# A change to a kernel

A Trainium2 kernel in Tile. Each change is traced through the code before it is run; then its result is given, and at the end why.

## The inputs

From the reference program:

~~~python
D_MODEL = 1024
BATCH = 1
SEQ = 2048
DEPTH = 2
CHUNK = 64
N_META = 16
EPS = 1e-6
N_EVEN = (DEPTH + 1) // 2
N_ODD = DEPTH // 2
CONV_W = 4
LRU_WIDTH = D_MODEL
LRU_BLOCKS = 4
LRU_BLOCK = LRU_WIDTH // LRU_BLOCKS
RG_LRU_C = 8.0
SSD_WIDTH = D_MODEL
SSD_HEAD_DIM = 64
SSD_HEADS = SSD_WIDTH // SSD_HEAD_DIM
SSD_GROUPS = 2
SSD_HPG = SSD_HEADS // SSD_GROUPS
SSD_STATE = 128
SSD_CHUNK = CHUNK
SSD_CONV_DIM = SSD_WIDTH + 2 * SSD_GROUPS * SSD_STATE
EVEN_SPLITS = (LRU_WIDTH, 2 * LRU_WIDTH, 2 * LRU_WIDTH + SSD_WIDTH,
               2 * LRU_WIDTH + SSD_WIDTH + SSD_CONV_DIM)
EVEN_IN = 2 * LRU_WIDTH + SSD_WIDTH + SSD_CONV_DIM + SSD_HEADS
EVEN_MIX = LRU_WIDTH + SSD_WIDTH
SB_HEADS = 16
SB_HEAD_DIM = D_MODEL // SB_HEADS
SB_WIDTH = SB_HEADS * SB_HEAD_DIM
SB_BLOCK = 128
ODD_IN = 4 * SB_WIDTH
kernel_name = 'hybrid_rglru_ssd_stickbreaking_meta'
~~~

The reference program's inputs, by name, type and shape:

~~~text
x: float32 [1, 2048, 1024]
meta: float32 [16, 1024]
even_norm: float32 [1, 1024]
even_w_in: float32 [1, 1024, 4624]
lru_conv_w: float32 [1, 4, 1024]
lru_conv_b: float32 [1, 1024]
lru_w_a: float32 [1, 4, 256, 256]
lru_b_a: float32 [1, 1024]
lru_w_x: float32 [1, 4, 256, 256]
lru_b_x: float32 [1, 1024]
lru_lambda: float32 [1, 1024]
ssd_conv_w: float32 [1, 4, 1536]
ssd_conv_b: float32 [1, 1536]
ssd_dt_bias: float32 [1, 16]
ssd_a_log: float32 [1, 16]
ssd_d: float32 [1, 16]
ssd_norm: float32 [1, 1024]
even_w_out: float32 [1, 2048, 1024]
odd_norm: float32 [1, 1024]
odd_w_in: float32 [1, 1024, 4096]
odd_w_out: float32 [1, 1024, 1024]
final_norm: float32 [1024]
~~~

## The kernel

This version passes the check below. Parts that the changes do not touch are left out, as marked.

~~~python
from contextlib import ExitStack
import concourse.bass as bass
import concourse.tile as tile
from concourse import mybir
from concourse.masks import make_identity
from concourse._compat import with_exitstack
F32 = mybir.dt.float32
F32R = mybir.dt.float32r
F16 = mybir.dt.float16
I32 = mybir.dt.int32
AF = mybir.ActivationFunctionType
ALU = mybir.AluOpType
AX = mybir.AxisListType
PSUM = bass.MemoryType.PSUM
DRAM = bass.MemoryType.DRAM
P = 128
D = 1024
KT = 8
NM = 16
SEQ = 2048
L = NM + SEQ
EPS = 1e-6
HEADS = 16
EXP_MASK = 0x7F800000
TILES = [(0, NM)] + [(NM + P * i, P) for i in range(SEQ // P)]
NT = len(TILES)
CHUNKS = [(0, 412), (412, 412), (824, 412), (1236, 412), (1648, 416)]
CW = 416
@with_exitstack
def trunk_kernel(ctx: ExitStack, tc: tile.TileContext, a: dict, out: bass.AP, stop=None):
    nc = tc.nc
    V, S, G, T = nc.vector, nc.scalar, nc.gpsimd, nc.tensor
    def pool(name, bufs=1, side="left", space=None, stack=None):
        kw = dict(name=name, bufs=bufs, reuse_waits="tile")
        if space is not None:
            kw["space"] = space
        if side == "right":
            kw["side"] = "right"
        return (stack or ctx).enter_context(tc.tile_pool(**kw))
# ... lines 40 to 48 left out
    ya_d = dram.tile([2, P, KT, L], F16, name="ya_d")
    xbc_d = dram.tile([P, 12, L], F32, name="xbc_d")
    z_d = dram.tile([L, D], F32, name="z_d")
    ac_d = dram.tile([HEADS, NT, P], F32, name="ac_d")
    h1_d = dram.tile([L, D], F32, name="h1_d")
    o_d = dram.tile([P, KT, SEQ], F32, name="o_d")
    ident = const.tile([P, P], F32, name="ident")
    make_identity(nc, ident)
    ones = const.tile([P, P], F32, name="ones")
    V.memset(ones, 1.0)
    tri = const.tile([P, P], F32, name="tri")
    G.affine_select(out=tri, in_=ones, pattern=[[1, P]], compare_op=ALU.is_ge,
                    fill=0.0, base=0, channel_multiplier=-1)
    nhalf = const.tile([P, 1], F32, name="nhalf")
    V.memset(nhalf, -0.5)
    uh = slab.tile([P, KT, L], F16, name="uh")
    ul = slab.tile([P, KT, L], F16, name="ul")
    def rows(t):
        t0, n = TILES[t]
        return meta if t == 0 else x[0, t0 - NM:t0 - NM + n, :]
    def pow2_floor(dst, src):
        V.tensor_scalar(out=dst, in0=src, scalar1=1e-30, scalar2=None, op0=ALU.max)
        V.tensor_scalar(out=dst.bitcast(I32), in0=dst.bitcast(I32), scalar1=EXP_MASK,
                        scalar2=None, op0=ALU.bitwise_and)
    def rstd_of(ss, n, width, k=1.0):
        r = small.tile([P, 1], F32, name="rstd")
        V.tensor_scalar(out=r[:n], in0=ss[:n], scalar1=1.0 / (width * k * k),
                        scalar2=EPS / (k * k), op0=ALU.mult, op1=ALU.add)
        G.tensor_tensor(out=r[:n], in0=r[:n], in1=nhalf[:n], op=ALU.pow)
        return r
    def scaled_gain(p, src, name):
        row = p.tile([P, D], F32, name=name)
        nc.sync.dma_start(out=row, in_=src.rearrange("(o n) -> o n", o=1).to_broadcast([P, D]))
        m = small.tile([P, 1], F32, name="gm")
        V.tensor_reduce(out=m, in_=row, op=ALU.max, axis=AX.X, apply_absolute_value=True)
        p2 = small.tile([P, 1], F32, name="gp")
        pow2_floor(p2, m)
        r = small.tile([P, 1], F32, name="gr")
        V.reciprocal(out=r, in_=p2)
        V.tensor_scalar(out=row, in0=row, scalar1=r, scalar2=512.0, op0=ALU.mult, op1=ALU.mult)
        inv = const.tile([P, 1], F32, name=name + "_inv")
        V.tensor_scalar(out=inv, in0=p2, scalar1=1.0 / 512.0, scalar2=None, op0=ALU.mult)
        return row, inv
    class WPrep:
        def __init__(self, wp, ps_pool, inv_u, width, groups):
            self.wp, self.ps, self.inv_u, self.width = wp, ps_pool, inv_u, width
            self.groups, self.raws, self.ready = groups, {}, {}
        def load(self, i):
            if i >= len(self.groups):
                return
            src = self.groups[i]
            n = src.shape[1]
            raw = self.wp.tile([P, KT, self.width], F32, name="wraw", bufs=2)
            nc.sync.dma_start(out=raw[:, :, :n], in_=src.rearrange("(k p) c -> p k c", p=P))
            self.raws[i] = raw, n
        def scale(self, i):
            if i >= len(self.groups):
                return
            raw, n = self.raws[i]
            m = small.tile([P, 1], F32, name="wm")
            V.tensor_reduce(out=m, in_=raw[:, :, :n], op=ALU.max, axis=AX.XY, apply_absolute_value=True)
            ps = self.ps.tile([P, 1], F32, name="wps", tag="misc")
            T.matmul(ps, ones, m, start=True, stop=True)
            p2 = small.tile([P, 1], F32, name="wp2")
            pow2_floor(p2, ps)
            s = small.tile([P, 1], F32, name="ws")
            V.reciprocal(out=s, in_=p2)
            V.tensor_scalar(out=s, in0=s, scalar1=16384.0, scalar2=None, op0=ALU.mult)
            c = small.tile([P, 1], F32, name="wc", bufs=4)
# ... lines 118 to 120 left out
        def split(self, i):
            if i >= len(self.groups):
                return
            raw, n = self.raws.pop(i)
            s, c = self.ready[i]
            hi = self.wp.tile([P, KT, self.width], F16, name="whi", bufs=2)
            lo = self.wp.tile([P, KT, self.width], F16, name="wlo", bufs=2)
            S.activation(out=hi[:, :, :n], in_=raw[:, :, :n], func=AF.Copy, scale=s)
            V.scalar_tensor_tensor(out=lo[:, :, :n], in0=raw[:, :, :n], scalar=s, in1=hi[:, :, :n],
                                   op0=ALU.mult, op1=ALU.subtract)
            self.ready[i] = hi, lo, c
        def take(self, i):
            return self.ready.pop(i)
    def mm3(ps, lhs, rhs, nk, start=True, stop=True):
        lh, ll = lhs
        rh, rl = rhs
        for k in range(nk):
            T.matmul(ps, lh(k), rh(k), start=start and k == 0, stop=False)
            T.matmul(ps, lh(k), rl(k), start=False, stop=False)
            T.matmul(ps, ll(k), rh(k), start=False, stop=stop and k == nk - 1)
    def softplus(p, xin, dst, n, rows_=P):
        shape = list(xin.shape)
        t = [p.tile([P] + shape[1:], F32, name=f"sp{n}{i}") for i in range(3)]
        e, s2, q = [v[:rows_] for v in t]
        V.scalar_tensor_tensor(out=e, in0=xin, scalar=-1.0, in1=xin, op0=ALU.mult, op1=ALU.max)
        S.activation(out=e, in_=e, func=AF.Exp, scale=-1.0)
        V.tensor_scalar(out=q, in0=e, scalar1=2.0, scalar2=None, op0=ALU.add)
        V.reciprocal(out=q, in_=q)
        V.tensor_tensor(out=e, in0=e, in1=q, op=ALU.mult)
        V.tensor_tensor(out=s2, in0=e, in1=e, op=ALU.mult)
        V.tensor_scalar(out=q, in0=s2, scalar1=1.0 / 17, scalar2=None, op0=ALU.mult)
        for d in (15, 13, 11, 9, 7, 5, 3):
            V.scalar_tensor_tensor(out=q, in0=q, scalar=1.0 / d, in1=s2, op0=ALU.add, op1=ALU.mult)
        V.scalar_tensor_tensor(out=q, in0=q, scalar=1.0, in1=e, op0=ALU.add, op1=ALU.mult)
        V.tensor_scalar(out=e, in0=xin, scalar1=0.0, scalar2=None, op0=ALU.max)
        V.scalar_tensor_tensor(out=dst, in0=q, scalar=2.0, in1=e, op0=ALU.mult, op1=ALU.add)
    prm = const.tile([P, KT, 9], F32, name="prm")
    scv = const.tile([P, 12, 5], F32, name="scv")
    nsp = const.tile([P, KT], F32, name="nsp")
    psp = const.tile([P, KT], F32, name="psp")
    ysc = const.tile([P, 2 * KT], F32, name="ysc")
    def split_transposed(src, n, hi, lo, k0, c0, ps_pool):
        tr = ps_pool.tile([P, 4, P], F32, name="tr", bufs=2)
        for k in range(4):
            T.transpose(tr[:, k, :n], src[:n, k * P:(k + 1) * P], ident[:n, :n])
        S.activation(out=hi[:, k0:k0 + 4, c0:c0 + n], in_=tr[:, :, :n], func=AF.Copy)
        V.tensor_tensor(out=lo[:, k0:k0 + 4, c0:c0 + n], in0=tr[:, :, :n],
                        in1=hi[:, k0:k0 + 4, c0:c0 + n], op=ALU.subtract)
    def normalise(src, n, grow, junk):
        ss = small.tile([P, 1], F32, name="ss")
        S.activation(out=junk[:n], in_=src[:n], func=AF.Square, accum_out=ss[:n])
        r = rstd_of(ss, n, D)
        V.scalar_tensor_tensor(out=src[:n], in0=src[:n], scalar=r[:n], in1=grow[:n],
                               op0=ALU.mult, op1=ALU.mult)
    groups = []
    for j in range(4):
        groups.append(w_in0[:, 256 * j:256 * j + 256])
        groups.append(w_in0[:, 1024 + 256 * j:1280 + 256 * j])
    groups.append(w_in0[:, 4608:4624])
    for j in range(6):
        groups.append(w_in0[:, 3072 + 256 * j:3328 + 256 * j])
    for j in range(4):
        groups.append(w_in0[:, 2048 + 256 * j:2304 + 256 * j])
    sA = ctx.enter_context(ExitStack())
    wp = pool("wp", stack=sA)
    psA = pool("psA", bufs=1, space=PSUM, stack=sA)
    with ExitStack() as s0:
# ... lines 188 to 190 left out
        prep = WPrep(wp, psA, inv0, 256, groups)
        prep_load, prep_scale, prep_split = prep.load, prep.scale, prep.split
        ready = prep.ready
        for t in range(NT):
            t0, n = TILES[t]
            xt = p0.tile([P, D], F32, name="xt", bufs=4)
# ... lines 197 to 202 left out
            jk = p0.tile([P, D], F16, name="jk", bufs=2)
# ... lines 204 to 207 left out
        pr = p01.tile([9, D], F32, name="pr")
# ... lines 209 to 212 left out
        pq = p01.tile([5, 1536], F32, name="pq")
        nc.sync.dma_start(out=pq[0:4], in_=a["ssd_conv_w"][0])
        nc.sync.dma_start(out=pq[4:5], in_=a["ssd_conv_b"])
        tp = psA.tile([P, KT, 9], F32, name="tp", tag="misc")
        for k in range(KT):
            T.transpose(tp[:, k, :], pr[:, k * P:(k + 1) * P], ident[:9, :9])
        V.tensor_copy(out=prm, in_=tp)
        tq = psA.tile([P, 12, 5], F32, name="tq", tag="misc")
        for k in range(12):
            T.transpose(tq[:, k, :], pq[:, k * P:(k + 1) * P], ident[:5, :5])
        V.tensor_copy(out=scv, in_=tq)
        nl = p01.tile([P, KT], F32, name="nl")
        V.tensor_scalar(out=nl, in0=prm[:, :, 7], scalar1=-1.0, scalar2=None, op0=ALU.mult)
        softplus(p01, nl, psp, "a")
        V.tensor_scalar(out=nsp, in0=psp, scalar1=-8.0, scalar2=None, op0=ALU.mult)
        V.tensor_scalar(out=psp, in0=psp, scalar1=8.0, scalar2=None, op0=ALU.mult)
    bg = []
    def step(n=1):
        for _ in range(n):
            if bg:
                bg.pop(0)()
    def feature_chunk(hi, lo, h, c0, n):
        ps = psA.tile([P, CW], F32, name="acc", bufs=4)
        mm3(ps[:, :n],
            (lambda k: hi[:, k, h * P:(h + 1) * P], lambda k: lo[:, k, h * P:(h + 1) * P]),
            (lambda k: uh[:, k, c0:c0 + n], lambda k: ul[:, k, c0:c0 + n]), KT)
        return ps
    def conv_block(p, ps, c0, n, cvec, wv, bv, wlast, xprev, dst, defer):
        xin = p.tile([P, 3 + CW], F32, name="xin", bufs=3)
        S.activation(out=xin[:, 3:3 + n], in_=ps[:, :n], func=AF.Copy, scale=cvec)
# ... lines 243 to 247 left out
        S.activation(out=dst[:, c0:c0 + n], in_=ps[:, :n], func=AF.Identity, scale=wlast, bias=bv)
# ... lines 249 to 253 left out
    with ExitStack() as sl:
        lr = pool("lr", bufs=1, side="right", stack=sl)
        for j in range(4):
            hi, lo, c = ready.pop(gi)
            lx = []
            for h in range(2):
                kt = 2 * j + h
                wl = small.tile([P, 1], F32, name="wl")
                V.tensor_scalar(out=wl, in0=prm[:, kt, 3:4], scalar1=c, scalar2=None, op0=ALU.mult)
                lxt = lr.tile([P, L], F32, name="lx", bufs=2)
# ... lines 264 to 278 left out
            for nm in ("lru_w_a", "lru_w_x"):
                graw = lr.tile([P, 2, 256], F32, name="graw", bufs=1)
                nc.sync.dma_start(out=graw, in_=a[nm][0, j].rearrange("(k p) c -> p k c", p=P))
                gh = lr.tile([P, 2, 256], F32R, name="gh", bufs=2)
                gl = lr.tile([P, 2, 256], F32R, name="gl", bufs=2)
# ... lines 284 to 286 left out
            R = [lr.tile([P, L], F32, name="R", bufs=2) for _ in range(2)]
            I = [lr.tile([P, L], F32, name="I", bufs=2) for _ in range(2)]
            H = [lr.tile([P, L], F32, name="H", bufs=2) for _ in range(2)]
            for ci, (c0, n) in enumerate(CHUNKS):
                xh = lr.tile([P, 2, CW], F32R, name="xh", bufs=2)
                xl = lr.tile([P, 2, CW], F32R, name="xl", bufs=2)
# ... lines 293 to 296 left out
                for h in range(2):
                    kt = 2 * j + h
                    for w, dst, bi in ((gw[0], R, 5), (gw[1], I, 6)):
                        ps = psA.tile([P, CW], F32, name="acc", bufs=4)
# ... lines 301 to 307 left out
            def chain(h, kt, R, I, H):
                q = lr.tile([P, L // 2], F32, name="q", bufs=1)
# ... lines 310 to 329 left out
            for h in range(2):
                kt = 2 * j + h
                for ci, (c0, n) in enumerate(CHUNKS):
                    ps = feature_chunk(hi, lo, h, c0, n)
                    sg = lr.tile([P, CW], F32, name="sg", bufs=2)
# ... lines 335 to 340 left out
                m = small.tile([P, 1], F32, name="ym")
                V.tensor_reduce(out=m, in_=H[h], op=ALU.max, axis=AX.X, apply_absolute_value=True)
                p2 = small.tile([P, 1], F32, name="yp")
                pow2_floor(p2, m)
                s = small.tile([P, 1], F32, name="ysx")
# ... lines 346 to 355 left out
    V.tensor_scalar(out=ysc[:, KT:], in0=prm[:, :, 8], scalar1=1.0 / 1024.0, scalar2=None, op0=ALU.mult)
    sB = ctx.enter_context(ExitStack())
    dtp = pool("dtp", side="right", stack=sB)
    da = dtp.tile([P, NT, HEADS], F32, name="da")
    dtt = dtp.tile([P, NT, HEADS], F32, name="dtt")
    act = dtp.tile([P, NT, HEADS], F32, name="act")
    eac = dtp.tile([P, NT, HEADS], F32, name="eac")
    ela = dtp.tile([P, NT, HEADS], F32, name="ela")
    dst_ = dtp.tile([P, NT, HEADS], F32, name="dst_")
    dsk = dtp.tile([P, HEADS], F32, name="dsk")
# ... lines 366 to 370 left out
    dps = psA.tile([P, NT, HEADS], F32, name="dps", tag="misc")
# ... lines 372 to 376 left out
    with ExitStack() as sd:
        pd = pool("pd", side="right", stack=sd)
        db = pd.tile([P, HEADS], F32, name="db")
        al = pd.tile([P, HEADS], F32, name="al")
        for dst, nm in ((db, "ssd_dt_bias"), (al, "ssd_a_log"), (dsk, "ssd_d")):
            nc.sync.dma_start(out=dst, in_=a[nm].to_broadcast([P, HEADS]))
        S.activation(out=al, in_=al, func=AF.Exp)
        V.tensor_scalar(out=al, in0=al, scalar1=-1.0, scalar2=None, op0=ALU.mult)
        V.memset(dtt[:, 0, :], 0.0)
        V.memset(da[:, 0, :], 0.0)
        for r0, ts_ in ((NM, slice(0, 1)), (P, slice(1, NT))):
            nn = ts_.stop - ts_.start
            xx = pd.tile([P, nn, HEADS], F32, name="xx%d" % nn)[:r0]
# ... lines 390 to 396 left out
        cps = psA.tile([P, NT * HEADS], F32, name="cps", tag="misc")
        T.matmul(cps, tri, daf, start=True, stop=True)
        lps = psA.tile([P, NT * HEADS], F32, name="lps", tag="misc")
        T.matmul(lps, ones, daf, start=True, stop=True)
        actf = act.rearrange("p t h -> p (t h)")
        V.tensor_copy(out=actf, in_=cps)
        S.activation(out=eac.rearrange("p t h -> p (t h)"), in_=actf, func=AF.Exp)
        S.activation(out=ela.rearrange("p t h -> p (t h)"), in_=lps, func=AF.Exp)
        dsf = dst_.rearrange("p t h -> p (t h)")
        V.tensor_tensor(out=dsf, in0=lps, in1=actf, op=ALU.subtract)
        S.activation(out=dsf, in_=dsf, func=AF.Exp)
        V.tensor_tensor(out=dsf, in0=dsf, in1=dtt.rearrange("p t h -> p (t h)"), op=ALU.mult)
        for q in range(0, NT, 4):
            m = min(4, NT - q)
            aps = psA.tile([HEADS, 4, P], F32, name="aps", tag="misc")
            for i in range(m):
                T.matmul(aps[:, i, :], da[:, q + i, :], tri, start=True, stop=True)
            asb = pd.tile([HEADS, 4, P], F32, name="asb")
# ... lines 415 to 417 left out
    with ExitStack() as sx:
        xb = pool("xb", bufs=1, stack=sx)
        for j in range(6):
            hi, lo, c = ready.pop(gi)
            for h in range(2):
                b = 2 * j + h
                wl = small.tile([P, 1], F32, name="wl")
                V.tensor_scalar(out=wl, in0=scv[:, b, 3:4], scalar1=c, scalar2=None, op0=ALU.mult)
                cv = xb.tile([P, L], F32, name="cv", bufs=2)
# ... lines 427 to 437 left out
        woh = wo.tile([P, 16, D], F16, name="woh")
        wol = wo.tile([P, 16, D], F16, name="wol")
        wmx = small.tile([P, 16], F32, name="wmx")
        def wo_pass1(k):
            wr = xb.tile([P, D], F32, name="wr", bufs=3)
            nc.sync.dma_start(out=wr, in_=w_out0[k * P:(k + 1) * P, :])
            V.tensor_scalar(out=wr, in0=wr, scalar1=ysc[:, k:k + 1], scalar2=None, op0=ALU.mult)
            V.tensor_reduce(out=wmx[:, k:k + 1], in_=wr, op=ALU.max, axis=AX.X, apply_absolute_value=True)
        wst = const.tile([P, 16], F32, name="wst")
        woc = const.tile([P, 1], F32, name="woc")
        def wo_scale():
            m = small.tile([P, 1], F32, name="wm")
            V.tensor_reduce(out=m, in_=wmx, op=ALU.max, axis=AX.X)
            ps = psA.tile([P, 1], F32, name="wps", tag="misc")
            T.matmul(ps, ones, m, start=True, stop=True)
            p2 = small.tile([P, 1], F32, name="wp2")
            pow2_floor(p2, ps)
            s = small.tile([P, 1], F32, name="ws")
            V.reciprocal(out=s, in_=p2)
            V.tensor_scalar(out=wst, in0=ysc, scalar1=s, scalar2=16384.0, op0=ALU.mult, op1=ALU.mult)
            V.tensor_scalar(out=woc, in0=p2, scalar1=1.0 / 16384.0, scalar2=None, op0=ALU.mult)
        def wo_pass2(k):
            wr = xb.tile([P, D], F32, name="wr", bufs=3)
            nc.sync.dma_start(out=wr, in_=w_out0[k * P:(k + 1) * P, :])
            S.activation(out=woh[:, k, :], in_=wr, func=AF.Copy, scale=wst[:, k:k + 1])
            V.scalar_tensor_tensor(out=wol[:, k, :], in0=wr, scalar=wst[:, k:k + 1], in1=woh[:, k, :],
                                   op0=ALU.mult, op1=ALU.subtract)
# ... lines 465 to 467 left out
        for j in range(4):
            hi, lo, c = ready.pop(gi)
            for t in range(NT):
                t0, n = TILES[t]
                ps = psA.tile([P, CW], F32, name="acc", bufs=4)
# ... lines 473 to 475 left out
                zt = xb.tile([P, 256], F32, name="zt", bufs=3)
# ... lines 477 to 487 left out
    with ExitStack() as sb:
# ... lines 489 to 493 left out
        for g in range(2):
            st = pb1.tile([P, 512], F32, name="st%d" % g)
            V.memset(st, 0.0)
            stt.append(st)
        def bc(ap, n, m):
            return ap[:n].unsqueeze(2).to_broadcast([n, m, 64])
        def v3(ap):
            return ap.rearrange("p (h d) -> p h d", d=64)
        B = {}
        def loads_a(t):
            t0, n = TILES[t]
            b = B[t] = {}
            b["xs"] = pb.tile([P, 12, P], F32, name="xs", bufs=2)
            nc.sync.dma_start(out=b["xs"][:, :, :n], in_=xbc_d[:, :, t0:t0 + n])
            b["acr"] = []
            for g in range(4):
                acr = pb.tile([P, 4, P], F32, name="acr", bufs=5)
                nc.sync.dma_start(out=acr[:n, :, :n],
                                  in_=ac_d[4 * g:4 * g + 4, t, :n].unsqueeze(0).to_broadcast([n, 4, n]))
                b["acr"].append(acr)
        def load_z(t):
            t0, n = TILES[t]
            b = B[t]
            b["sz"] = pb.tile([P, D], F32, name="sz", bufs=1)
            nc.sync.dma_start(out=b["sz"][:n], in_=z_d[t0:t0 + n, :])
        def load_y(t):
            t0, n = TILES[t]
            b = B[t]
            b["ya"] = pb.tile([P, 2, KT, P], F16, name="ya", bufs=1)
            nc.sync.dma_start(out=b["ya"][:, 0, :, :n], in_=ya_d[0, :, :, t0:t0 + n])
            nc.sync.dma_start(out=b["ya"][:, 1, :, :n], in_=ya_d[1, :, :, t0:t0 + n])
        def load_h(t):
            t0, n = TILES[t]
            b = B[t]
            b["h"] = pb.tile([P, D], F32, name="h", bufs=1)
            nc.sync.dma_start(out=b["h"][:n], in_=rows(t))
        def s1(t):
# ... lines 531 to 533 left out
            gps = qb.tile([P, 2, P], F32, name="gps", tag="gb")
            for g in range(2):
                T.matmul(gps[:n, g, :n], xs[:, 8 + g, :n], xs[:, 10 + g, :n], start=True, stop=True)
            gm = pb1.tile([P, 2, P], F32, name="gmk")
            V.tensor_tensor(out=gm[:n, :, :n], in0=gps[:n, :, :n],
                            in1=tri[:n, :n].unsqueeze(1).to_broadcast([n, 2, n]), op=ALU.mult)
            bps = qb.tile([P, 2, P], F32, name="bps", tag="gb")
            for g in range(2):
                T.transpose(bps[:n, g, :], xs[:, 8 + g, :n], ident)
            bt = b["bt"] = pb1.tile([P, 2, P], F32, name="bt")
            S.activation(out=bt[:n], in_=bps[:n], func=AF.Copy)
            X = b["X"] = pb1.tile([P, D], F32, name="X")
            for k0 in (0, 4):
                xps = qb.tile([P, 512], F32, name="tr", bufs=2)
                for k in range(4):
                    T.transpose(xps[:n, k * P:(k + 1) * P], xs[:, k0 + k, :n], ident)
                S.activation(out=X[:n, k0 * P:k0 * P + 512], in_=xps[:n], func=AF.Copy)
            xd = b["xd"] = pb1.tile([P, D], F32, name="xd")
            xe = b["xe"] = pb1.tile([P, D], F32, name="xe")
# ... lines 553 to 555 left out
            for g in range(4):
                acr = b["acr"][g]
                for e in range(4):
                    hh = 4 * g + e
                    V.tensor_scalar(out=acr[:n, e, :n], in0=acr[:n, e, :n], scalar1=act[:n, t, hh:hh + 1],
                                    scalar2=0.0, op0=ALU.subtract, op1=ALU.min)
                S.activation(out=acr[:n, :, :n], in_=acr[:n, :, :n], func=AF.Exp)
                V.tensor_tensor(out=acr[:n, :, :n], in0=acr[:n, :, :n],
                                in1=gm[:n, g // 2, :n].unsqueeze(1).to_broadcast([n, 4, n]), op=ALU.mult)
            b["y"] = pb1.tile([P, D], F32, name="y")
        def s2(t, g):
            t0, n = TILES[t]
            b = B[t]
            gs = slice(512 * g, 512 * g + 512)
            hs = slice(8 * g, 8 * g + 8)
            st = stt[g]
            yo = qb.tile([P, 512], F32, name="sac", bufs=3)
            T.matmul(yo[:n], b["xs"][:, 10 + g, :n], st, start=True, stop=True)
            yd = qb.tile([P, 512], F32, name="sac", bufs=3)
            for e in range(8):
                T.matmul(yd[:n, 64 * e:64 * e + 64], b["acr"][2 * g + e // 4][:n, e % 4, :n],
                         b["xd"][:n, 512 * g + 64 * e:512 * g + 64 * e + 64], start=True, stop=True)
            dsp = qb.tile([P, 512], F32, name="sac", bufs=3)
            T.matmul(dsp, b["bt"][:n, g, :], b["xe"][:n, gs], start=True, stop=True)
            y = b["y"][:n, gs]
            G.tensor_tensor(out=v3(st), in0=v3(st), in1=bc(ela[:, t, hs], P, 8), op=ALU.mult)
            V.tensor_tensor(out=v3(y), in0=v3(yo[:n]), in1=bc(eac[:, t, hs], n, 8), op=ALU.mult)
            V.tensor_tensor(out=y, in0=y, in1=yd[:n], op=ALU.add)
            V.tensor_tensor(out=st, in0=st, in1=dsp, op=ALU.add)
            V.tensor_tensor(out=y, in0=y, in1=b["X"][:n, gs], op=ALU.add)
            V.tensor_tensor(out=y, in0=y, in1=b["sz"][:n, gs], op=ALU.mult)
            ss = small.tile([P, 1], F32, name="ssb")
            S.activation(out=b["xd"][:n, gs], in_=y, func=AF.Square, accum_out=ss[:n])
            r = rstd_of(ss, n, 512, 1024.0)
            S.activation(out=y, in_=y, func=AF.Copy, scale=r[:n])
        def s3(t):
            t0, n = TILES[t]
            b = B[t]
            b["yb"] = pb1.tile([P, 2, KT, P], F16, name="yb")
            for k0 in (0, 4):
                split_transposed(b["y"][:, k0 * P:k0 * P + 512], n, b["yb"][:, 0], b["yb"][:, 1], k0, 0, qb)
        def o_part(t, part):
            t0, n = TILES[t]
            b = B[t]
            if part == 0:
                b["ops"] = [qb.tile([P, 512], F32, name="ops%d" % h) for h in range(2)]
            y = b["ya"] if part == 0 else b["yb"]
            for h in range(2):
                hs = slice(512 * h, 512 * h + 512)
                mm3(b["ops"][h][:n],
                    (lambda k: y[:, 0, k, :n], lambda k: y[:, 1, k, :n]),
                    (lambda k: woh[:, 8 * part + k, hs], lambda k: wol[:, 8 * part + k, hs]),
                    KT, start=part == 0, stop=part == 1)
        def o_done(t):
            t0, n = TILES[t]
            b = B[t]
            h1 = b["h"]
            for h in range(2):
                hs = slice(512 * h, 512 * h + 512)
                V.scalar_tensor_tensor(out=h1[:n, hs], in0=b["ops"][h][:n], scalar=woc[:n], in1=h1[:n, hs],
                                       op0=ALU.mult, op1=ALU.add)
            nc.sync.dma_start(out=h1_d[t0:t0 + n, :], in_=h1[:n])
            normalise(h1, n, g1row, pb1.tile([P, D], F16, name="jkb"))
        def u_part(t):
            t0, n = TILES[t]
            for k0 in (0, 4):
                split_transposed(B[t]["h"][:, k0 * P:k0 * P + 512], n, uh, ul, k0, t0, qb)
            del B[t]
        loads_a(0)
# ... lines 625 to 649 left out
    if stop == "B":
# ... lines 651 to 654 left out
        nc.sync.dma_start(out=a["dbg_ul"], in_=ul)
        return
    with ExitStack() as sc:
        wp1 = pool("wp1", stack=sc)
        pc = pool("pc", stack=sc)
        qc = pool("qc", space=PSUM, stack=sc)
        onehot = pc.tile([P, 528], F32, name="onehot")
        V.memset(onehot[:, 0:400], 0.0)
        V.tensor_copy(out=onehot[:, 400:528], in_=ident)
        zero = pc.tile([P, 1], F32, name="zero")
        V.memset(zero, 0.0)
        class PSWrap:
            def tile(self, shape, dt, name=None, tag=None):
                return qc.tile(shape, dt, name=name, tag="acc")
        groups = []
        for p in range(8):
            for i in (1, 2, 0, 3):
                groups.append(w_in1[:, D * i + P * p:D * i + P * p + P])
        prep = WPrep(wp1, PSWrap(), inv1, P, groups)
        DN = 2.0 ** -16
        pairs = {}
        done = {-1: 4}
        def split_ps(ps, shape, hname, lname, bufs=2):
            h = pc.tile([P] + shape, F16, name=hname, bufs=bufs)
            l = pc.tile([P] + shape, F16, name=lname, bufs=bufs)
            S.activation(out=h, in_=ps, func=AF.Copy, scale=DN)
            V.scalar_tensor_tensor(out=l, in0=ps, scalar=DN, in1=h, op0=ALU.mult, op1=ALU.subtract)
            return h, l
        def proj(p):
            yield lambda: p < 2 or done[p - 2] == 4
            d = pairs[p] = {"q": {}, "g": {}}
            gi = 4 * p
            if p == 0:
                prep.load(0)
                prep.load(1)
                prep.scale(0)
                prep.split(0)
            def ahead(i, stage):
                if stage == 0:
                    prep.load(i + 1)
                elif stage == 1:
                    prep.scale(i)
                else:
                    prep.split(i)
            d["k"] = kk = pc.tile([P, 2, L], F16, name="kk", bufs=2)
            def fchunk(hi, lo, c0, n, res):
                ps = qc.tile([P, 512], F32, name="acc")
                res.append(ps)
                for k0 in range(0, KT, 2):
                    mm3(ps[:, :n], (lambda k: hi[:, k0 + k, :], lambda k: lo[:, k0 + k, :]),
                        (lambda k: uh[:, k0 + k, c0:c0 + n], lambda k: ul[:, k0 + k, c0:c0 + n]), 2,
                        start=k0 == 0, stop=k0 == KT - 2)
                    yield
            hi, lo, ck = prep.take(gi)
            for ci, (c0, n) in enumerate(CHUNKS):
                res = []
                yield from fchunk(hi, lo, c0, n, res)
                h, l = split_ps(res[0][:, :n], [n], "sth", "stl")
                nc.sync.dma_start(out=kk[0:64, 0, c0:c0 + n], in_=h[0:64])
                nc.sync.dma_start(out=kk[64:P, 0, c0:c0 + n], in_=l[0:64])
                nc.sync.dma_start(out=kk[0:64, 1, c0:c0 + n], in_=l[64:P])
                nc.sync.dma_start(out=kk[64:P, 1, c0:c0 + n], in_=h[64:P])
                if ci < 3:
                    ahead(gi + 1, ci)
                yield
            hi, lo, cv = prep.take(gi + 1)
            d["v"] = vv = pc.tile([P, 2, NT, P], F16, name="vv", bufs=2)
            co = pc.tile([P, 1], F32, name="co", bufs=2)
            V.tensor_scalar(out=co, in0=cv, scalar1=2.0, scalar2=None, op0=ALU.mult)
            d["co"] = co
            for gix, tg in enumerate(([0], [1, 2, 3, 4], [5, 6, 7, 8], [9, 10, 11, 12], [13, 14, 15, 16])):
                ps = qc.tile([P, 4, P], F32, name="acc")
                for ti, t in enumerate(tg):
                    t0, n = TILES[t]
                    mm3(ps[:n, ti, :],
                        (lambda k: uh[:, k, t0:t0 + n], lambda k: ul[:, k, t0:t0 + n]),
                        (lambda k: hi[:, k, :], lambda k: lo[:, k, :]), KT)
                    yield
                vh, vl = vv[:n, 0, tg[0]:tg[-1] + 1, :], vv[:n, 1, tg[0]:tg[-1] + 1, :]
                S.activation(out=vh, in_=ps[:n, :len(tg), :], func=AF.Copy, scale=DN)
                V.scalar_tensor_tensor(out=vl, in0=ps[:n, :len(tg), :], scalar=DN, in1=vh,
                                       op0=ALU.mult, op1=ALU.subtract)
                if gix < 3:
                    ahead(gi + 2, gix)
                yield
            hi, lo, cq = prep.take(gi + 2)
            cz = pc.tile([P, 1], F32, name="cz", bufs=2)
            V.tensor_scalar(out=cz, in0=ck, scalar1=cq, scalar2=2.0 ** 29, op0=ALU.mult, op1=ALU.mult)
            ncz = pc.tile([P, 1], F32, name="ncz", bufs=2)
            V.tensor_scalar(out=ncz, in0=cz, scalar1=-1.0, scalar2=None, op0=ALU.mult)
            d["cz"], d["ncz"] = cz, ncz
            for ci in range(4):
                c0 = NM + 512 * ci
                yield lambda: done[p - 1] >= ci
                res = []
                yield from fchunk(hi, lo, c0, 512, res)
                h = pc.tile([P, 512], F16, name="sth", bufs=2)
                qt = pc.tile([P, 3, 512], F16, name="qt", bufs=5)
                S.activation(out=h, in_=res[0], func=AF.Copy, scale=DN)
                V.scalar_tensor_tensor(out=qt[:, 2, :], in0=res[0], scalar=DN, in1=h,
                                       op0=ALU.mult, op1=ALU.subtract)
                for hd in range(2):
                    for s0 in (0, 64):
                        nc.sync.dma_start(out=qt[s0:s0 + 64, hd, :], in_=h[64 * hd:64 * hd + 64])
                d["q"][ci] = qt
                if ci < 3:
                    ahead(gi + 3, ci)
                yield
            d["ready"] = True
            hi, lo, cg = prep.take(gi + 3)
            for ci in range(4):
                c0 = NM + 512 * ci
                yield lambda: done[p - 1] >= ci + 1
                res = []
                yield from fchunk(hi, lo, c0, 512, res)
                sg = pc.tile([P, 512], F32, name="sg", bufs=4)
                S.activation(out=sg, in_=res[0], func=AF.Sigmoid, scale=cg)
                V.scalar_tensor_tensor(out=sg, in0=res[0], scalar=cg, in1=sg, op0=ALU.mult, op1=ALU.mult)
                d["g"][ci] = sg
                if ci < 3:
                    ahead(gi + 4, ci)
                yield
        def attn(p):
            d = pairs[p]
            units = []
            for i in range(4):
                top = NM + 512 * (i + 1)
                for k0 in [NM + 512 * m for m in range(i, 0, -1)] + [0]:
                    units.append((i, k0, (512 if k0 else 528), k0 + (512 if k0 else 528) == top))
            carry = {}
            def zstep(u, hd, j, store):
                i, k0, w, diag = u
                wd = w - 512 + P * (j + 1) if diag else w
                zp = qc.tile([P, 1024], F32, name="zp", bufs=2)
                kk, qt = d["k"], d["q"][i]
                for c0 in range(0, wd, 512):
                    n = min(512, wd - c0)
                    ks = slice(k0 + c0, k0 + c0 + n)
                    T.matmul(zp[:, c0:c0 + n], qt[:, hd, P * j:P * j + P], kk[:, hd, ks],
                             start=True, stop=False)
                    hp = slice(64 * hd, 64 * hd + 64)
                    T.matmul(zp[:, c0:c0 + n], qt[hp, 2, P * j:P * j + P], kk[hp, hd, ks],
                             start=False, stop=True)
                wt = pc.tile([P, 528], F32, name="wt", bufs=16)
                e = pc.tile([P, 529], F32, name="e", bufs=4)
                S.activation(out=e[:, :wd], in_=zp[:, :wd], func=AF.Sigmoid, scale=d["ncz"])
                S.activation(out=wt[:, :wd], in_=zp[:, :wd], func=AF.Sigmoid, scale=d["cz"])
                if diag:
                    G.memset(e[:, wd:wd + 1], 0.0)
                    V.tensor_tensor_scan(out=e[:, :wd][:, ::-1], data0=e[:, :wd][:, ::-1],
                                         data1=onehot[:, 528 - wd:][:, ::-1], initial=0.0,
                                         op0=ALU.mult, op1=ALU.max)
                else:
                    cr = carry[hd, j]
                    G.tensor_copy(out=e[:, wd:wd + 1], in_=cr)
                    V.tensor_tensor_scan(out=e[:, :wd][:, ::-1], data0=e[:, :wd][:, ::-1],
                                         data1=zero.to_broadcast([P, wd]), initial=cr,
                                         op0=ALU.mult, op1=ALU.max)
                if k0:
                    cr = pc.tile([P, 1], F32, name="carry", bufs=20)
                    G.tensor_copy(out=cr, in_=e[:, 0:1])
                    carry[hd, j] = cr
                V.tensor_tensor(out=wt[:, :wd], in0=wt[:, :wd], in1=e[:, 1:wd + 1], op=ALU.mult)
                store[hd, j] = wt
            def zsteps(u, store):
                for hd in range(2):
                    for j in range(4):
                        zstep(u, hd, j, store)
                        yield
            def tstep(u, sub, store):
                i, k0, w, diag = u
                off, kn, vt, jmin = sub
                r = []
                for hd in range(2):
                    tp = qc.tile([P, 512], F32, name="tp", bufs=2)
                    for j in range(jmin, 4):
                        T.transpose(tp[:kn, P * j:P * j + P], store[hd, j][:, off:off + kn], ident)
                    hi = pc.tile([P, 512], F16, name="hi", bufs=4)
                    lo = pc.tile([P, 512], F16, name="lo", bufs=4)
                    js = slice(P * jmin, 512)
                    S.activation(out=hi[:kn, js], in_=tp[:kn, js], func=AF.Copy, scale=32768.0)
                    V.scalar_tensor_tensor(out=lo[:kn, js], in0=tp[:kn, js], scalar=32768.0, in1=hi[:kn, js],
                                           op0=ALU.mult, op1=ALU.subtract)
                    r.append((hi, lo))
                return r
            def pstep(op, sub, r, first, last):
                off, kn, vt, jmin = sub
                js = slice(P * jmin, 512)
                vv = d["v"]
                for q, (vi, wi) in enumerate(((0, 0), (1, 0), (0, 1))):
                    for hd in range(2):
                        T.matmul(op[64 * hd:64 * hd + 64, js], vv[:kn, vi, vt, 64 * hd:64 * hd + 64],
                                 r[hd][wi][:kn, js], start=first and q == 0, stop=last and q == 2)
            def subs_of(u):
                i, k0, w, diag = u
                r = []
                for m in range(4):
                    o = (NM if k0 == 0 else 0) + P * m
                    r.append((o, P, (k0 + o - NM) // P + 1, m if diag else 0))
                if k0 == 0:
                    r.append((0, NM, 0, 0))
                return r
            store = {}
            for _ in zsteps(units[0], store):
                yield
            pend = None
            for ui, u in enumerate(units):
                i, k0, w, diag = u
                if diag:
                    op = qc.tile([P, 512], F32, name="op", bufs=1)
                nstore = {}
                zs = zsteps(units[ui + 1], nstore) if ui + 1 < len(units) else iter(())
                subs = subs_of(u)
                for si, sub in enumerate(subs):
                    r = tstep(u, sub, store)
                    next(zs, None)
                    if pend is not None:
                        pend()
                    next(zs, None)
                    first, last = diag and si == 0, k0 == 0 and si == len(subs) - 1
                    def pend(op=op, sub=sub, r=r, first=first, last=last, i=i):
                        pstep(op, sub, r, first, last)
                        if last:
                            og = pc.tile([P, 512], F32, name="og", bufs=2)
                            V.scalar_tensor_tensor(out=og, in0=op, scalar=d["co"], in1=d["g"][i],
                                                   op0=ALU.mult, op1=ALU.mult)
                            nc.sync.dma_start(out=o_d[:, p, 512 * i:512 * i + 512], in_=og)
                            done[p] += 1
                    if k0 == 0 and si == len(subs) - 1:
                        pend()
                        pend = None
                    yield
                for _ in zs:
                    pass
                store = nstore
        def all_proj():
            for p in range(8):
                yield from proj(p)
        stream = all_proj()
        gate = [None]
        def advance():
            if gate[0] is not None:
                if not gate[0]():
                    return False
                gate[0] = None
            gate[0] = next(stream, None)
            return True
        acc = 0.0
        for p in range(8):
            done[p] = 0
            while not pairs.get(p, {}).get("ready"):
                assert advance()
            for _ in attn(p):
                acc += 1.75
                while acc >= 1.0:
                    acc -= 1.0
                    advance()
    if stop == "C":
        nc.sync.dma_start(out=a["dbg_o"], in_=o_d)
        return
    with ExitStack() as se:
        pe = pool("pe", bufs=2, stack=se)
        pe1 = pool("pe1", bufs=1, stack=se)
        qe = pool("qe", bufs=2, space=PSUM, stack=se)
        fg = pe1.tile([P, D], F32, name="fg")
        nc.sync.dma_start(out=fg, in_=a["final_norm"].rearrange("(o n) -> o n", o=1).to_broadcast([P, D]))
        w1h = pe1.tile([P, KT, D], F32R, name="w1h")
        w1l = pe1.tile([P, KT, D], F32R, name="w1l")
        for k in range(KT):
            wr = pe.tile([P, D], F32, name="wr")
# ... lines 925 to 927 left out
        def d_load(t):
            ot = pe.tile([P, KT, P], F32, name="ot")
            nc.sync.dma_start(out=ot, in_=o_d[:, :, P * t:P * t + P])
            h1 = pe.tile([P, D], F32, name="hd")
            nc.sync.dma_start(out=h1, in_=h1_d[NM + P * t:NM + P * t + P, :])
            oh = pe.tile([P, KT, P], F32R, name="oh")
            ol = pe.tile([P, KT, P], F32R, name="ol")
            S.activation(out=oh, in_=ot, func=AF.Copy)
            V.tensor_tensor(out=ol, in0=ot, in1=oh.bitcast(F32), op=ALU.subtract)
            return h1, oh, ol
        nxt = d_load(0)
        for t in range(SEQ // P):
            h1, oh, ol = nxt
            pss = []
            for h in range(2):
                hs = slice(512 * h, 512 * h + 512)
                ps = qe.tile([P, 512], F32, name="po%d" % h)
                mm3(ps, (lambda k: oh[:, k, :], lambda k: ol[:, k, :]),
                    (lambda k: w1h[:, k, hs], lambda k: w1l[:, k, hs]), KT)
                pss.append(ps)
            if t + 1 < SEQ // P:
                nxt = d_load(t + 1)
            for h in range(2):
                hs = slice(512 * h, 512 * h + 512)
                V.tensor_tensor(out=h1[:, hs], in0=h1[:, hs], in1=pss[h], op=ALU.add)
            jk = pe.tile([P, D], F16, name="jke")
            ss = small.tile([P, 1], F32, name="sse")
# ... lines 955 to 958 left out
_INS = ['x', 'meta', 'even_norm', 'even_w_in', 'lru_conv_w', 'lru_conv_b', 'lru_w_a', 'lru_b_a',
# ... lines 960 to 962 left out
_OUTS = [((1, 2048, 1024), 'float32')]
def kernel(**inputs):
# ... lines 965 to 968 left out
    from concourse.bass_utils import run_bass_kernel_spmd as _run
    nc = _bacc.Bacc("TRN2", target_bir_lowering=False, num_devices=1)
    arrays, args = {}, {}
    for name in _INS:
        v = _np.ascontiguousarray(inputs[name])
        arrays[f"in_{name}_dram"] = v
        args[name] = nc.dram_tensor(f"in_{name}_dram", v.shape, _mybir.dt.from_np(v.dtype), kind="ExternalInput").ap()
    shape, dtype = _OUTS[0]
    res = nc.dram_tensor("out_0_dram", shape, _mybir.dt.from_np(_np.dtype(dtype)), kind="ExternalOutput").ap()
    with _tile.TileContext(nc) as tc:
        trunk_kernel(tc, args, res)
    r = _run(nc, [arrays], core_ids=[0])
    return r.results[0]["out_0_dram"]
~~~

## The check

Each version is built for the chip and then run in the instruction-level simulator with its race detector on. The run must end, and the outputs must be finite and agree with the reference within bounds. A version can fail by a data race, a semaphore race, a deadlock, NaN or inf, wrong values, a read of memory that it has not written, or a refusal by the build. The simulator fills memory that was never written with NaN and refuses most reads of bytes that still belong to an earlier tile. Tile gives a tile its slot at its first write; tiles of one tag take their slots in the order in which the code first writes them, while other ready work may be reordered; a deadlock over slots is found when the kernel is built.

## Change 1, to the kernel above

~~~diff
--- before.py
+++ after.py
@@ -22,6 +22,7 @@
 EPS = 1e-6
 HEADS = 16
 EXP_MASK = 0x7F800000
+POOLW = (1, 3, 5, 7)
 TILES = [(0, NM)] + [(NM + P * i, P) for i in range(SEQ // P)]
 NT = len(TILES)
 CHUNKS = [(0, 412), (412, 412), (824, 412), (1236, 412), (1648, 416)]
@@ -658,14 +659,16 @@
         wp1 = pool("wp1", stack=sc)
         pc = pool("pc", stack=sc)
         qc = pool("qc", space=PSUM, stack=sc)
-        onehot = pc.tile([P, 528], F32, name="onehot")
-        V.memset(onehot[:, 0:400], 0.0)
-        V.tensor_copy(out=onehot[:, 400:528], in_=ident)
+        onehot = pc.tile([P, 512], F32, name="onehot")
+        V.memset(onehot[:, 0:384], 0.0)
+        V.tensor_copy(out=onehot[:, 384:512], in_=ident)
+        inj = pc.tile([P, 2, 8, NM + 1], F32, name="inj")
+        V.memset(inj, 0.0)
         zero = pc.tile([P, 1], F32, name="zero")
         V.memset(zero, 0.0)
         class PSWrap:
             def tile(self, shape, dt, name=None, tag=None):
-                return qc.tile(shape, dt, name=name, tag="acc")
+                return qc.tile(shape, dt, name=name, tag="acc", bufs=2)
         groups = []
         for p in range(8):
             for i in (1, 2, 0, 3):
@@ -698,7 +701,7 @@
                     prep.split(i)
             d["k"] = kk = pc.tile([P, 2, L], F16, name="kk", bufs=2)
             def fchunk(hi, lo, c0, n, res):
-                ps = qc.tile([P, 512], F32, name="acc")
+                ps = qc.tile([P, 512], F32, name="acc", bufs=2)
                 res.append(ps)
                 for k0 in range(0, KT, 2):
                     mm3(ps[:, :n], (lambda k: hi[:, k0 + k, :], lambda k: lo[:, k0 + k, :]),
@@ -723,7 +726,7 @@
             V.tensor_scalar(out=co, in0=cv, scalar1=2.0, scalar2=None, op0=ALU.mult)
             d["co"] = co
             for gix, tg in enumerate(([0], [1, 2, 3, 4], [5, 6, 7, 8], [9, 10, 11, 12], [13, 14, 15, 16])):
-                ps = qc.tile([P, 4, P], F32, name="acc")
+                ps = qc.tile([P, 4, P], F32, name="acc", bufs=2)
                 for ti, t in enumerate(tg):
                     t0, n = TILES[t]
                     mm3(ps[:n, ti, :],
@@ -778,31 +781,28 @@
             d = pairs[p]
             units = []
             for i in range(4):
-                top = NM + 512 * (i + 1)
-                for k0 in [NM + 512 * m for m in range(i, 0, -1)] + [0]:
-                    units.append((i, k0, (512 if k0 else 528), k0 + (512 if k0 else 528) == top))
+                for m in range(i, -1, -1):
+                    units.append((i, NM + 512 * m, m == i))
+                units.append((i, 0, False))
             carry = {}
+            def zmul(zp, hd, i, j, ks):
+                kk, qt = d["k"], d["q"][i]
+                hp = slice(64 * hd, 64 * hd + 64)
+                T.matmul(zp, qt[:, hd, P * j:P * j + P], kk[:, hd, ks], start=True, stop=False)
+                T.matmul(zp, qt[hp, 2, P * j:P * j + P], kk[hp, hd, ks], start=False, stop=True)
             def zstep(u, hd, j, store):
-                i, k0, w, diag = u
-                wd = w - 512 + P * (j + 1) if diag else w
-                zp = qc.tile([P, 1024], F32, name="zp", bufs=2)
-                kk, qt = d["k"], d["q"][i]
-                for c0 in range(0, wd, 512):
-                    n = min(512, wd - c0)
-                    ks = slice(k0 + c0, k0 + c0 + n)
-                    T.matmul(zp[:, c0:c0 + n], qt[:, hd, P * j:P * j + P], kk[:, hd, ks],
-                             start=True, stop=False)
-                    hp = slice(64 * hd, 64 * hd + 64)
-                    T.matmul(zp[:, c0:c0 + n], qt[hp, 2, P * j:P * j + P], kk[hp, hd, ks],
-                             start=False, stop=True)
-                wt = pc.tile([P, 528], F32, name="wt", bufs=16)
-                e = pc.tile([P, 529], F32, name="e", bufs=4)
+                i, k0, diag = u
+                wd = P * (j + 1) if diag else 512
+                zp = qc.tile([P, 512], F32, name="zp", bufs=3)
+                zmul(zp[:, :wd], hd, i, j, slice(k0, k0 + wd))
+                wt = pc.tile([P, 512], F32, name="wt", bufs=16)
+                e = pc.tile([P, 513], F32, name="e", bufs=4)
                 S.activation(out=e[:, :wd], in_=zp[:, :wd], func=AF.Sigmoid, scale=d["ncz"])
                 S.activation(out=wt[:, :wd], in_=zp[:, :wd], func=AF.Sigmoid, scale=d["cz"])
                 if diag:
                     G.memset(e[:, wd:wd + 1], 0.0)
                     V.tensor_tensor_scan(out=e[:, :wd][:, ::-1], data0=e[:, :wd][:, ::-1],
-                                         data1=onehot[:, 528 - wd:][:, ::-1], initial=0.0,
+                                         data1=onehot[:, 512 - wd:][:, ::-1], initial=0.0,
                                          op0=ALU.mult, op1=ALU.max)
                 else:
                     cr = carry[hd, j]
@@ -810,19 +810,47 @@
                     V.tensor_tensor_scan(out=e[:, :wd][:, ::-1], data0=e[:, :wd][:, ::-1],
                                          data1=zero.to_broadcast([P, wd]), initial=cr,
                                          op0=ALU.mult, op1=ALU.max)
-                if k0:
+                if k0 > NM:
                     cr = pc.tile([P, 1], F32, name="carry", bufs=20)
                     G.tensor_copy(out=cr, in_=e[:, 0:1])
                     carry[hd, j] = cr
-                V.tensor_tensor(out=wt[:, :wd], in0=wt[:, :wd], in1=e[:, 1:wd + 1], op=ALU.mult)
+                else:
+                    G.tensor_copy(out=inj[:, i % 2, 4 * hd + j, NM:NM + 1], in_=e[:, 0:1])
+                weng = G if (4 * hd + j) % 8 in POOLW else V
+                weng.tensor_tensor(out=wt[:, :wd], in0=wt[:, :wd], in1=e[:, 1:wd + 1], op=ALU.mult)
                 store[hd, j] = wt
+            def mstep(u, store):
+                i = u[0]
+                zps = []
+                for hd in range(2):
+                    zp = qc.tile([P, 4, NM], F32, name="zp", bufs=3)
+                    for j in range(4):
+                        zmul(zp[:, j, :], hd, i, j, slice(0, NM))
+                    zps.append(zp)
+                wm = pc.tile([P, 8, NM], F32, name="wm", bufs=2)
+                em = pc.tile([P, 8, NM + 1], F32, name="em", bufs=2)
+                G.memset(em[:, :, NM:NM + 1], 0.0)
+                for hd in range(2):
+                    hs = slice(4 * hd, 4 * hd + 4)
+                    S.activation(out=em[:, hs, 0:NM], in_=zps[hd], func=AF.Sigmoid, scale=d["ncz"])
+                    S.activation(out=wm[:, hs], in_=zps[hd], func=AF.Sigmoid, scale=d["cz"])
+                ef = em.rearrange("p a b -> p (a b)")[:, ::-1]
+                V.tensor_tensor_scan(out=ef, data0=ef, data1=inj[:, i % 2].rearrange("p a b -> p (a b)")[:, ::-1],
+                                     initial=0.0, op0=ALU.mult, op1=ALU.max)
+                V.tensor_tensor(out=wm, in0=wm, in1=em[:, :, 1:NM + 1], op=ALU.mult)
+                for hd in range(2):
+                    for j in range(4):
+                        store[hd, j] = wm[:, 4 * hd + j, :]
             def zsteps(u, store):
+                if u[1] == 0:
+                    mstep(u, store)
+                    yield
+                    return
                 for hd in range(2):
                     for j in range(4):
                         zstep(u, hd, j, store)
                         yield
             def tstep(u, sub, store):
-                i, k0, w, diag = u
                 off, kn, vt, jmin = sub
                 r = []
                 for hd in range(2):
@@ -846,20 +874,16 @@
                         T.matmul(op[64 * hd:64 * hd + 64, js], vv[:kn, vi, vt, 64 * hd:64 * hd + 64],
                                  r[hd][wi][:kn, js], start=first and q == 0, stop=last and q == 2)
             def subs_of(u):
-                i, k0, w, diag = u
-                r = []
-                for m in range(4):
-                    o = (NM if k0 == 0 else 0) + P * m
-                    r.append((o, P, (k0 + o - NM) // P + 1, m if diag else 0))
+                i, k0, diag = u
                 if k0 == 0:
-                    r.append((0, NM, 0, 0))
-                return r
+                    return [(0, NM, 0, 0)]
+                return [(P * m, P, (k0 - NM) // P + m + 1, m if diag else 0) for m in range(4)]
             store = {}
             for _ in zsteps(units[0], store):
                 yield
             pend = None
             for ui, u in enumerate(units):
-                i, k0, w, diag = u
+                i, k0, diag = u
                 if diag:
                     op = qc.tile([P, 512], F32, name="op", bufs=1)
                 nstore = {}
~~~

### Trace

1. The diff, hunk by hunk.
- `POOLW = (1, 3, 5, 7)`: new constant.
- `onehot` shrinks to `[P, 512]`, identity in columns 384:512; new SBUF tile `inj` `[P, 2, 8, 17]`, zeroed by VectorE.
- `PSWrap`, `fchunk` and the value projection: PSUM tag `acc` gets `bufs=2`.
- `units`: per query block `i`, key blocks `m = i..0` at `k0 = NM + 512*m`, then a meta unit `(i, 0, False)`.
- `zmul` holds the two score matmuls; `zp` becomes `[P, 512]`, `bufs=3`; `wt` is 512 wide, `e` 513.
- The carry goes to `carry` when `k0 > NM`, else to `inj[:, i % 2, 4*hd+j, 16]`; the `wt` multiply runs on GpSimd for odd `4*hd+j`.
- New `mstep`: two `zp` tiles `[P, 4, 16]`, `wm`, `em`, one scan over 136 columns.
- `zsteps`, `tstep`, `subs_of` and the main loop take the three-field unit.
- No explicit semaphore is touched.

2. PSUM space in `qc`. A bank is 2 KiB per partition, 8 banks. Before: `acc` 1, `zp` 2 × 4 KiB = 4, `tp` 2, `op` 1, total 8. After: `acc` 2, `zp` 3 × 2 KiB = 3, `tp` 2, `op` 1, total 8. It fits exactly. All three `acc` allocations in `qc` carry `bufs=2`, both `zp` allocations `bufs=3`. The `mstep` tile needs 256 B and takes one bank-sized slot.

3. SBUF. Added per partition: `inj` 2·8·17·4 = 1088 B, `wm` 2 × 512 = 1024 B, `em` 2 × 544 = 1088 B: 3200 B. Removed: `wt` 16 × 64 = 1024 B, `e` 4 × 64 = 256 B, `onehot` 64 B: 1344 B. Net growth is about 1.9 KB; the total cannot be formed, since lines declaring other pools are left out.

4. Key coverage. `i=0`: `(0,16,True)`, `(0,0,False)`. `i=2`: `k0` = 1040 (diag), 528, 16, 0. `i=3`: 1552 (diag), 1040, 528, 16, 0. The widest read is 1552+512 = 2064 = `L`, inside `kk`, whose `CHUNKS` end at 1648+416 = 2064. `subs_of`: `k0=16` gives `vt` 1..4; `k0=1552` gives 1536//128 + m + 1 = 13..16 < `NT` = 17; the meta unit gives `vt=0`, `kn=16`, rows that the `[0]` group writes with `n=16`. Offsets `P*m` now start at column 0 of `wt`, which is key `k0`.

5. Diagonal mask. `onehot[:, 512 - wd:]` for `j=0`, `wd=128`, is columns 384:512, the identity; for `j=3` it is the whole tile. The 1 for partition r sits at column `wd-128+r`, key `k0+128j+r`, the query's own position. The reversed scan from 0.0 stays 0 right of it, becomes 1 at it, then multiplies leftward. `wt[:, c]` takes `e[:, c+1]`: nonzero only for c below the diagonal. `tstep` with `jmin=m` reads columns 128m:128m+128 of tiles with j ≥ m, within `wd`.

6. Carry chain. Does every non-diagonal `zstep` find its carry? For `i=2`: the diag unit (1040 > 16) writes `carry`; unit 528 reads it and writes a new one; unit 16 reads that and takes the `else` branch into `inj`. For `i=0` the diag unit has `k0 = NM`, not greater, and writes `inj` directly. The meta unit leaves `zsteps` through `mstep` and never touches `carry`. At most 16 carries are live against `bufs=20`.

7. Is `inj` complete when `mstep` is traced? `mstep` for unit `ui+1` is traced by `next(zs)` during unit `ui`, the `k0=16` unit, whose own eight `zstep`s were all traced earlier: by `for _ in zsteps(units[0], store)` for `i=0`, otherwise during the preceding four-sub unit (8 `next` calls, then `for _ in zs: pass`). So all 8 column-16 writes precede the scan's read. Columns 0:16 hold the zeros of `V.memset(inj, 0.0)`. The GpSimd write and the VectorE read are accesses to one tile, ordered by Tile; the rewrite of half `i % 2` two blocks later follows the earlier scan in the same way.

8. The merged scan. Flat index a·17+b, reversed, starts at a=7, b=16: state = max(0·0, carry₇) = carry₇, because `G.memset(em[:, :, NM:NM + 1], 0.0)` zeroes that column and the carry is ≥ 0. b=15..0: state = max(state·e, 0). At a=6, b=16: max(0·state, carry₆) = carry₆, so segments reset; state is finite, so no NaN. `wm[:, a, b]` takes `em[:, a, b+1]`, with `em[:, a, 16]` = carry: the same as the old columns 0:16 of the 528-wide unit. Indices agree: `hs = 4*hd..`, `4*hd + j` in `inj` and `store`. Every byte of `em` and `wm` is written before use. Both scan inputs start at partition 0, so the different-quadrant hang cannot arise.

9. Accumulation groups in the meta `zp`. Four groups share one bank. The Trainium skill (PSUM — Partial Sum Buffer) states that a first matmul clears the written-bits of the bank, not the data, and warns against two open groups. `zmul` issues `start=True` then `stop=True` before the next j begins, and matmuls complete in program order, so each 16-column group is finished before its bits are cleared; the data stay for the Sigmoid reads.

10. Row tiles. The second matmul for `hd=1` uses partitions 64:128, following a full 128-row matmul that occupies all rows into the same bank. In `mstep` the next write to that bank is again full-row, and the two heads have separate tiles, hence separate banks. No pair of disjoint row tiles writes one PSUM tile.

11. GpSimd multiply. `wt` and `e` are fp32 SBUF tiles, so no PSUM operand appears. Its neighbours are the copies of `e[:, 0:1]`, the copy or memset into `e[:, wd]` and the memset of column `NM` of `em`; all operands span partitions 0:128 aligned, so each Q7 core reads only partitions it owns. The Trainium skill (SBUF — State Buffer) describes the shared port as a lock that blocks, a speed matter.

12. Slots. `wt`, 16 bufs: units now write 8, 8, 0, 8…; the next unit's 8 are written while the current 8 are read, peak 16. During the meta unit none of the current ones is held. `zp`: `mstep` holds 2 of 3, each freed by Sigmoids depending only on it and free `wm`/`em` slots. `wm`, 2 bufs, is released by the meta `tstep`. `hi`/`lo`, 4 bufs: pending 2 plus current 2.

13. `op`, 1 buf. `last` is `k0 == 0 and si == len(subs) - 1`, now the single meta sub: earlier `pend()` runs, then the new one at once, writing `og` and `done[p] += 1` once per block, four per pair. `first` still falls on diag `si=0`, `jmin=0`, all 512 columns, each head in its own quadrants.

14. Pacing. Yields per `attn`: 8 + 40 + 4 = 52, as before (8 + 44). `d["g"][i]` must exist at the last sub: `done[p-1]` = 4 already, each gate chunk costs 6 advances, and block 0 ends after 12 yields, 21 advances; block 3 after 51 yields. `d["q"]` is complete before `ready`.

15. Weighing. No fault was found in space, indices, accumulation or slots. The riskiest new access is the scan's read of `inj[:, i % 2]` with `em`; it is closed by `V.memset(inj, 0.0)`, the `G.tensor_copy` into column `NM` traced before it, and the memset of `em` column `NM`. Left open are the SBUF margin and the exactly full PSUM. The forecast is a pass.

Verdict before the run: it passes the check (chance of passing: 82 in 100).

### Result

The version passed the check.

## Why change 1 passed

A near version failed with a data race:

~~~text
PsumBankConflict: PSUM bank conflict (core 0): PE WRITE(zp_14361) and the earlier PE WRITE(zp_14361) both use PSUM bank 3, partitions 0-31, and nothing orders them: the earlier instruction is PE instruction #16984 and engine PE is only synchronized with PE instructions through #16936. PSUM collision: two Tensor Engine matmuls from different row tiles (stationary operands at SBUF partitions 0 and 64, tiling mode 64x128) write the same PSUM bank quadrant (partitions 0-127 and 0-127) without ordering. The PE array runs different row tiles of one tiling mode concurrently; on trn2 this is NRT error 1004 (PSUM_COLLISION) at 4 or more fp32 columns per matmul and silently wrong sums at 1-2 columns.
[cut]
~~~

From that version to this one:

~~~diff
--- before.py
+++ after.py
@@ -822,13 +822,17 @@
             def mstep(u, store):
                 i = u[0]
-                zp = qc.tile([P, 8, NM], F32, name="zp", bufs=3)
+                zps = []
                 for hd in range(2):
+                    zp = qc.tile([P, 4, NM], F32, name="zp", bufs=3)
                     for j in range(4):
-                        zmul(zp[:, 4 * hd + j, :], hd, i, j, slice(0, NM))
+                        zmul(zp[:, j, :], hd, i, j, slice(0, NM))
+                    zps.append(zp)
                 wm = pc.tile([P, 8, NM], F32, name="wm", bufs=2)
                 em = pc.tile([P, 8, NM + 1], F32, name="em", bufs=2)
                 G.memset(em[:, :, NM:NM + 1], 0.0)
-                S.activation(out=em[:, :, 0:NM], in_=zp, func=AF.Sigmoid, scale=d["ncz"])
-                S.activation(out=wm, in_=zp, func=AF.Sigmoid, scale=d["cz"])
+                for hd in range(2):
+                    hs = slice(4 * hd, 4 * hd + 4)
+                    S.activation(out=em[:, hs, 0:NM], in_=zps[hd], func=AF.Sigmoid, scale=d["ncz"])
+                    S.activation(out=wm[:, hs], in_=zps[hd], func=AF.Sigmoid, scale=d["cz"])
                 ef = em.rearrange("p a b -> p (a b)")[:, ::-1]
                 V.tensor_tensor_scan(out=ef, data0=ef, data1=inj[:, i % 2].rearrange("p a b -> p (a b)")[:, ::-1],
~~~

The weakest place was the meta scores in `mstep`. The second matmul of `zmul` takes `qt[hp, 2, ...]` with `hp = slice(64 * hd, 64 * hd + 64)`: partitions 0:64 for head 0, 64:128 for head 1. These are two row tiles, each writing all 128 output partitions.

The rule comes from the Trainium skill (PSUM — Partial Sum Buffer): different row tiles must not write one bank at the same time, and software has to keep them apart. The message agrees, including error 1004 at 4 or more fp32 columns; these matmuls write 16.

The near version put both heads into one `[P, 8, NM]` tile, 512 B per partition, so one bank. Its message names `zp_14361` twice, bank 3, and stationary operands at partitions 0 and 64. These are likely the second `zmul` matmuls of the two heads; it does not say which `j`. A full-row matmul stands between any such pair in the code, and the conflict was reported regardless.

The passing version allocates `zp = qc.tile([P, 4, NM], F32, name="zp", bufs=3)` inside `for hd in range(2)`, so each head writes its own bank. In `zstep` the same `zmul` is safe because each tile serves one `hd`. Chip behaviour: not run.

The trace in hindsight. The forecast was right. Step 10 decided it: "the two heads have separate tiles, hence separate banks". The full-row matmul it also cites gives no protection in the simulator, since the near version has it between the heads and still failed. Step 15 named the `inj` read as riskiest, while the near run broke at the `zp` bank.

Step 12 is false in "units now write 8, 8, 0, 8…": the units run `(0,16)`, meta, `(1,528)`, `(1,16)`, meta, so the counts are 8, 0, 8, 8, 0. The peak of 16 stands.

Step 3 could not form the SBUF total because of left-out lines. The pass settles that doubt and the 8-of-8 PSUM count for the build.

To carry over. When a change packs several small matmul outputs into one PSUM tile, check the start partition of each stationary operand: matmuls from different row tiles of one tiling mode (here 0:64 and 64:128) must not write the same PSUM bank quadrant without ordering; here separate PSUM tiles kept them apart, and a full-row matmul issued between them did not count as ordering in the simulator.
